# A change to a kernel

A Trainium2 kernel in Tile. Each change is traced through the code before it is run; then its result is given, and at the end why.

## The inputs

From the reference program:

~~~python
D_MODEL = 1024
BATCH = 1
SEQ = 1024
DEPTH = 2
DEC_BATCH = 8
DEC_SEQ = 8
PAST_LEN = 4096
PAGE_SIZE = 128
N_MIXERS = 2
N_ATTN_LAYERS = (DEPTH + 1) // 2
N_RET_LAYERS = DEPTH // 2
PLE_DIM = 256
ROPE_THETA = 10000.0
NORM_EPS = 1e-6
NEG_INF = -1e30
WINDOW = 128
ATTN_HEADS = 16
ATTN_KV_HEADS = 4
ATTN_HEAD_DIM = 64
ATTN_GROUP = ATTN_HEADS // ATTN_KV_HEADS
ATTN_Q_DIM = ATTN_HEADS * ATTN_HEAD_DIM
ATTN_KV_DIM = ATTN_KV_HEADS * ATTN_HEAD_DIM
ATTN_IN_DIM = 2 * ATTN_Q_DIM + 2 * ATTN_KV_DIM
RET_HEADS = 4
RET_QK_DIM = D_MODEL // RET_HEADS
RET_V_DIM = 2 * RET_QK_DIM
RET_VW = RET_HEADS * RET_V_DIM
RET_IN_DIM = 2 * D_MODEL + 2 * RET_VW
RET_CHUNK = 128
kernel_name = 'hybrid_swa_sink_retention_step'
_drawn_inputs = setup_inputs
def setup_inputs(seed: int = 0) -> dict:
    key = jax.random.key(seed)
    ks = jax.random.split(key, 18)
    f32 = jnp.float32
    nrm = lambda k, shape, scale: jax.random.normal(k, shape, f32) * scale
    return {
        'x_prompt': nrm(ks[0], (BATCH, SEQ, D_MODEL), 1.0),
        'x_sample': nrm(ks[1], (DEC_BATCH, DEC_SEQ, D_MODEL), 1.0),
        'cache_k_win': nrm(ks[2], (N_ATTN_LAYERS, DEC_BATCH, WINDOW, ATTN_KV_HEADS, ATTN_HEAD_DIM), 1.0),
        'cache_v_win': nrm(ks[3], (N_ATTN_LAYERS, DEC_BATCH, WINDOW, ATTN_KV_HEADS, ATTN_HEAD_DIM), 1.0),
        'state_ret': nrm(ks[4], (N_RET_LAYERS, DEC_BATCH, RET_HEADS, RET_QK_DIM, RET_V_DIM), 0.1),
        'p_prompt': nrm(ks[5], (DEPTH, BATCH, SEQ, PLE_DIM), 1.0),
        'p_sample': nrm(ks[6], (DEPTH, DEC_BATCH, DEC_SEQ, PLE_DIM), 1.0),
        'pre_norm': 1.0 + nrm(ks[7], (DEPTH, D_MODEL), 0.1),
        'post_norm': 1.0 + nrm(ks[8], (DEPTH, D_MODEL), 0.1),
        'w_in_attn': nrm(ks[9], (N_ATTN_LAYERS, D_MODEL, ATTN_IN_DIM), D_MODEL ** -0.5),
        'attn_sinks': nrm(ks[10], (N_ATTN_LAYERS, ATTN_HEADS), 0.5),
        'w_out_attn': nrm(ks[11], (N_ATTN_LAYERS, ATTN_Q_DIM, D_MODEL), ATTN_Q_DIM ** -0.5),
        'w_in_ret': nrm(ks[12], (N_RET_LAYERS, D_MODEL, RET_IN_DIM), D_MODEL ** -0.5),
        'w_out_ret': nrm(ks[13], (N_RET_LAYERS, RET_VW, D_MODEL), RET_VW ** -0.5),
        'w_ple': nrm(ks[14], (DEPTH, PLE_DIM, D_MODEL), PLE_DIM ** -0.5),
        'w_ple_gate': nrm(ks[15], (DEPTH, D_MODEL, D_MODEL), D_MODEL ** -0.5),
    }
def setup_inputs(seed=0):
    import zlib
    import numpy as np
    out = dict(_drawn_inputs(seed))
    spreads = {}
    factors = {'attn_sinks': 4.782}
    for name, (base, spread) in spreads.items():
        noise = np.random.default_rng([zlib.crc32(name.encode()), seed]).standard_normal(out[name].shape)
        drawn = base * np.exp(spread * noise) if base else spread * noise
        out[name] = __import__('jax').numpy.asarray(drawn.astype(out[name].dtype))
    for name, factor in factors.items():
        out[name] = (out[name] * factor).astype(out[name].dtype)
    return out
~~~

## The kernel

This version passes the check below. Parts that the changes do not touch are left out, as marked.

~~~python
from contextlib import ExitStack
from itertools import chain
import numpy as np
import concourse.bass as bass
import concourse.tile as tile
from concourse import mybir
F32 = mybir.dt.float32
F32R = mybir.dt.float32r
U32 = mybir.dt.uint32
AF = mybir.ActivationFunctionType
ALU = mybir.AluOpType
PSUM = bass.MemoryType.PSUM
DRAM = bass.MemoryType.DRAM
P = 128
D = 1024
KT = 8
TP = 1024
TS = 64
T = TP + TS
NB = 8
EPS = 1e-6
NEG = -1e30
RATE_ATTN, RATE_RET, RATE_RET_OUT = 0.6, 0.245, 0.6
DELAY_ATTN = 3
L0_ORDER = [(x[0], int(x[1])) for x in "g0 q1 q2 g1 q3 g2 g3 p0 p1".split()]
L1_SLOT = 40
CH = [(0, 384), (384, 384), (768, 320)]
def weave(main, fill, rate, due=0.0):
    for w in main:
        due += w * rate
        while due >= 1.0:
            due -= 1.0
            next(fill, None)
def script(main, acts):
    for i, w in enumerate(main):
        for f in acts.get(i, ()):
            f()
        yield w
def drain(gen):
    for _ in gen:
        pass
class Trunk:
    def __init__(self, ctx, tc, io):
        self.tc, self.nc, self.io = tc, tc.nc, io
        nc = self.nc
        self.const = ctx.enter_context(tc.tile_pool(name="const", bufs=1))
        self.apool = ctx.enter_context(tc.tile_pool(name="apool", bufs=8))
        self.wpool = ctx.enter_context(tc.tile_pool(name="wpool", bufs=3))
        self.small = ctx.enter_context(tc.tile_pool(name="small", bufs=4))
        self.dram = ctx.enter_context(tc.tile_pool(name="dram", bufs=1, space=DRAM))
        self.pj = ctx.enter_context(tc.tile_pool(name="pj", bufs=2, space=PSUM))
        self.pa = ctx.enter_context(tc.tile_pool(name="pa", bufs=4, space=PSUM))
        self.next_slot = 0
        self.next_raw = 0
        self.extra = {}
        self.done = set()
        self.raws = []
        self.ready = []
        self.nslots = io["wt"].shape[0]
        def scratch(name, shape):
            return self.dram.tile(shape, F32, name=name)
        self.ident = self.const.tile([P, P], F32, name="ident")
        self.ones = self.const.tile([P, 1], F32, name="ones")
        self.mhalf = self.const.tile([P, 4], F32, name="mhalf")
        self.gains = self.const.tile([P, 32], F32, name="gains")
        self.s_ple = [scratch(f"s_ple{i}", [P, KT, T]) for i in range(2)]
        self.s_k = scratch("s_k", [4, 2, 64, TP])
        self.s_q = scratch("s_q", [4, P, 4, TP])
        self.s_qs = scratch("s_qs", [4, 64, 4, TS])
        self.s_kn = scratch("s_kn", [64, 4, TS])
        self.s_v = scratch("s_v", [4, P, NB, 2, 64])
        self.s_og = scratch("s_og", [KT, P, T])
        self.s_x2 = scratch("s_x2", [P, KT, T])
        self.s_qk1 = scratch("s_qk1", [4, P, 2, 2, T])
        self.s_v1 = scratch("s_v1", [4, 9, P, 512])
        self.s_sg1 = scratch("s_sg1", [4, P, 4, T])
        self.s_og1 = scratch("s_og1", [16, P, T])
        self.s_kk = scratch("s_kk", [4, 8, 4, 8, 256])
        self.s_vv = scratch("s_vv", [4, 8, 4, 8, 512])
        self.s_ya = scratch("s_ya", [P, KT, T])
    def load_raw(self, cuts=1):
        i = self.next_raw
        if i >= self.nslots:
            return
        self.next_raw += 1
        raw = self.wpool.tile([P, 1024], F32, name="wraw", bufs=2)
        self.raws.append(raw)
        for h in range(cuts):
            sl = slice(h * 1024 // cuts, (h + 1) * 1024 // cuts)
            self.nc.sync.dma_start(raw[:, sl], self.io["wt"][i, :, sl])
            yield
    def prep(self, cuts=2):
        if self.next_slot >= self.nslots:
            return
        pool = self.extra.get(self.next_slot, self.wpool)
        self.next_slot += 1
        hi = pool.tile([P, 1024], F32R, name="whi")
        lo = pool.tile([P, 1024], F32R, name="wlo")
        raw = self.raws.pop(0)
        for h in range(cuts):
            sl = slice(h * 1024 // cuts, (h + 1) * 1024 // cuts)
            self.split(hi[:, sl], lo[:, sl], raw[:, sl])
        drain(self.load_raw())
        self.ready.append((hi, lo))
    def slot(self):
        return self.ready.pop(0)
    def mm_t(self, ps, w, wcols, acts, c, start=True, stop=True):
        mm = self.nc.tensor.matmul
        hi, lo = w
        last = len(acts) - 1
        for i, a in enumerate(acts):
            sl = wcols(i)
            mm(ps, hi[:, sl], a[c][:, 0], start=start and i == 0, stop=False)
            mm(ps, hi[:, sl], a[c][:, 1], start=False, stop=False)
            mm(ps, lo[:, sl], a[c][:, 0], start=False, stop=stop and i == last)
    def pair_t(self, acts, evac, single=False, more=False):
        ws = [self.slot(), self.slot()]
        cols = lambda kt: slice(kt * P, kt * P + P)
        for c, (c0, n) in enumerate(CH):
            ps = self.pj.tile([P, 2, 512], F32, name="pj")
            for j in range(2):
                self.mm_t(ps[:, j, :n], ws[j], cols, acts, c)
                if c == 2 or more and j == 0:
                    self.prep()
                if single and c == 2:
                    evac(c, ps[:, j:j + 1, :n], c0, n, j)
                elif j:
                    evac(c, ps[:, :, :n], c0, n)
                yield n / 100
    def quad_t(self, acts, evac, late=False):
        ws = [self.slot() for _ in range(len(self.ready))]
        cols = lambda kt: slice(kt * P, kt * P + P)
        for c, (c0, n) in enumerate(CH):
            for pr in range(2):
                ps = self.pj.tile([P, 2, 512], F32, name="pj")
                for j in range(2):
                    if len(ws) <= pr * 2 + j:
                        ws.append(self.slot())
                    self.mm_t(ps[:, j, :n], ws[pr * 2 + j], cols, acts, c)
                    if c == 2 and not (late and pr * 2 + j == 1):
                        self.prep()
                    if j:
                        evac(pr, c, ps[:, :, :n], c0, n)
                    yield n / 100
    def sample_cols(self, pool, acts, name="samp", bufs=1):
        samp = pool.tile([P, KT, P], F32R, name=name, bufs=bufs)
        for kt in range(KT):
            self.nc.vector.tensor_copy(samp[:, kt, :].rearrange("p (h t) -> p h t", h=2), acts[kt][2][:, :, 256:320].bitcast(F32))
        return samp
    def group_n(self, acts, samp, evac):
        ws = self.slot(), self.slot()
        mm = self.nc.tensor.matmul
        def product(i, o, kt, start, stop):
            w = ws[kt // 4]
            sl = slice(kt % 4 * 256, kt % 4 * 256 + 256)
            if i < 8:
                c, o0 = i // 3, i % 3 * P
                hi = acts[kt][c][:, 0, o0:o0 + P]
                lo = acts[kt][c][:, 1, o0:o0 + P]
                mm(o, hi, w[0][:, sl], start=start, stop=False)
                mm(o, hi, w[1][:, sl], start=False, stop=False)
                mm(o, lo, w[0][:, sl], start=False, stop=stop)
            else:
                both = samp()[:, kt, :]
                mm(o, both, w[0][:, sl], start=start, stop=False)
                mm(o, both, w[1][:, sl], start=False, stop=stop)
        last = self.pj.tile([P, 2, 512], F32, name="pj")
        banks = [self.pa.tile([P, 512], F32, name="pa") for _ in range(3)] + [last[:, 0], last[:, 1]]
        outs = [banks[i // 2][:, i % 2 * 256:i % 2 * 256 + 256] for i in range(9)]
        for kt in range(KT):
            for i in range(3):
                product(i, outs[i], kt, kt == 0 and i % 2 == 0, kt == KT - 1 and i % 2 == 1)
        for i in range(3):
            yield 2.6
        for i in range(3, 9):
            for kt in range(KT):
                product(i, outs[i], kt, kt == 0 and i % 2 == 0, kt == KT - 1 and (i % 2 == 1 or i == 8))
                if i == 8 and kt % 4 == 3:
                    self.prep()
            yield 2.6
            for j in {5: range(3), 8: range(3, 9)}.get(i, ()):
                evac(j, outs[j])
    def group_v(self, acts, samp, evac):
        ws = [self.slot() for _ in range(4)]
        mm = self.nc.tensor.matmul
        for i in range(9):
            if i % 2 == 0:
                ps = self.pj.tile([P, 2, 512], F32, name="pj")
            o = ps[:, i % 2]
            for kt in range(KT):
                w = ws[kt // 2]
                sl = slice(kt % 2 * 512, kt % 2 * 512 + 512)
                first, last = kt == 0, kt == KT - 1
                if i < 8:
                    c, o0 = i // 3, i % 3 * P
                    hi = acts[kt][c][:, 0, o0:o0 + P]
                    lo = acts[kt][c][:, 1, o0:o0 + P]
                    mm(o, hi, w[0][:, sl], start=first, stop=False)
                    mm(o, hi, w[1][:, sl], start=False, stop=False)
                    mm(o, lo, w[0][:, sl], start=False, stop=last)
                else:
                    both = samp()[:, kt, :]
                    mm(o, both, w[0][:, sl], start=first, stop=False)
                    mm(o, both, w[1][:, sl], start=False, stop=last)
                    if kt in (1, 7):
                        self.prep()
                if kt % 4 == 3:
                    if last:
                        evac(i, o)
                    yield 2.6
    def rms_cols(self, sq, n, r):
        nc = self.nc
        ps = self.pa.tile([P, 512], F32, name="pa")
        for j, s in enumerate([0, P, n - P]):
            nc.tensor.matmul(ps[:, j:j + 1], sq[:, s:s + P], self.ones, start=j == 0, stop=j == 2)
        v = self.small.tile([P, 3], F32, name="nv")
        nc.vector.tensor_scalar(out=v, in0=ps[:, 0:3], scalar1=1.0 / D, scalar2=EPS, op0=ALU.mult, op1=ALU.add)
        nc.gpsimd.tensor_tensor(out=r, in0=v, in1=self.mhalf[:, 0:3], op=ALU.pow)
    def rms_rows(self, n, r):
        bc = self.pa.tile([P, 512], F32, name="pa")
        for j in range(3):
            w = min(P, n - j * P)
            self.nc.tensor.matmul(bc[:, j * P:j * P + w], r[:, j:j + 1].broadcast_to([P, P]),
                                  self.ident[:, P - w:P], start=j == 0, stop=j == 2)
        return bc
    def norm_cols(self, c, sq):
        self.rms_cols(sq, CH[c][1], self.rcol[:, c, :])
        if c == 2:
            self.nc.vector.tensor_copy(self.rsamp, self.rcol[64:128, 2, 2:3])
    def norm_rows(self, c):
        nc = self.nc
        c0, n = CH[c]
        bc = self.rms_rows(n, self.rcol[:, c, :])
        nc.scalar.copy(self.rbc[:, 0, c0:c0 + n], bc[:, :n])
        for t in range(2):
            tab = self.cs[:, t, c0:c0 + n]
            nc.vector.tensor_tensor(out=tab, in0=tab, in1=bc[:, :n], op=ALU.mult)
        self.done.add(("rows", c))
    def norm_tiles(self, pool, which):
        self.cs = pool.tile([P, 2, T], F32, name="cs", bufs=1)
        self.rbc = pool.tile([P, 1, T], F32, name="rbc", bufs=1)
        self.rcol = pool.tile([P, 3, 3], F32, name="rcol", bufs=1)
        self.rsamp = pool.tile([TS, 1], F32, name="rsamp", bufs=1)
        self.nc.sync.dma_start(self.cs, self.io["rope"][which].rearrange("t p c -> p t c"))
    def scaled_split(self, acts, kt, c, x, gcol):
        g = self.gains[:, gcol + kt:gcol + kt + 1]
        hi, lo = acts[kt][c][:, 0], acts[kt][c][:, 1]
        self.nc.scalar.activation(hi, x, AF.Copy, scale=g)
        self.nc.vector.scalar_tensor_tensor(out=lo, in0=x, scalar=g, in1=hi.bitcast(F32), op0=ALU.mult, op1=ALU.subtract)
    def split(self, hi, lo, x):
        self.nc.scalar.copy(hi, x)
        self.nc.vector.tensor_tensor(out=lo, in0=x, in1=hi.bitcast(F32), op=ALU.subtract)
    def empty_acts(self):
        return [[None] * 3 for _ in range(KT)]
    def new_acts(self):
        acts = self.empty_acts()
        for c, (_, n) in enumerate(CH):
            for kt in range(KT):
                acts[kt][c] = self.apool.tile([P, 2, n], F32R, name=f"act{c}")
        return acts
    def ple_parts(self, layer, pool, raw, tags):
        acts = [[], []]
        for c, (c0, n) in enumerate(CH):
            t = pool.tile([P, 2, 2, n], F32R, name=tags[c][0], bufs=tags[c][1])
            x = raw.tile([P, 2, 384], F32, name="praw", bufs=1)[:, :, :n]
            self.nc.sync.dma_start(x, self.io["pT"][layer, :, :, c0:c0 + n])
            self.split(t[:, :, 0], t[:, :, 1], x)
            for k in range(2):
                acts[k].append(t[:, k])
        return acts
    def ple(self, layer, pool, acts):
        nc = self.nc
        for s in range(2):
            w = self.slot()
            for pr2 in range(2):
                for c, (c0, n) in enumerate(CH):
                    ps = self.pj.tile([P, 2, 512], F32, name="pj")
# ... lines 278 to 282 left out
                    st = pool.tile([P, 2, 384], F32, name="rp_a", bufs=3)[:, :, :n]
# ... lines 284 to 287 left out
    def rope(self, pool, ps, n, c0):
        nc = self.nc
        ta = pool.tile([P, 2, 384], F32, name="rp_a", bufs=3)[:, :, :n]
        tb = pool.tile([P, 2, 384], F32, name="rp_b", bufs=1)[:, :, :n]
        nc.vector.tensor_tensor(out=ta, in0=ps, in1=self.cs[:, 0:1, c0:c0 + n].broadcast_to([P, 2, n]), op=ALU.mult)
        nc.vector.tensor_tensor(out=tb, in0=ps, in1=self.cs[:, 1:2, c0:c0 + n].broadcast_to([P, 2, n]), op=ALU.mult)
        nc.vector.tensor_tensor(out=ta[:, 0, :], in0=ta[:, 0, :], in1=tb[:, 1, :], op=ALU.subtract)
        nc.vector.tensor_tensor(out=ta[:, 1, :], in0=ta[:, 1, :], in1=tb[:, 0, :], op=ALU.add)
        return ta
    def silu2(self, pool, out, ps, c0, n):
        nc = self.nc
        g = pool.tile([P, 2, 384], F32, name="rp_b", bufs=1)[:, :, :n]
        nc.vector.tensor_tensor(out=g, in0=ps, in1=self.rbc[:, :, c0:c0 + n].broadcast_to([P, 2, n]), op=ALU.mult)
        t = pool.tile([P, 2, 384], F32, name="rp_a", bufs=3)[:, :, :n]
        nc.scalar.activation(t, g, AF.Tanh, scale=0.5)
        nc.vector.scalar_tensor_tensor(out=out, in0=t, scalar=1.0, in1=g, op0=ALU.add, op1=ALU.mult)
    def start(self, l0):
        nc, tc = self.nc, self.tc
        with tc.tile_pool(name="st", bufs=1) as pool:
# ... lines 307 to 309 left out
            xs = [pool.tile([P, KT, n], F32, name=f"x{c}", bufs=1) for c, (_, n) in enumerate(CH)]
            def load_x(c, a, b):
                c0, n = CH[c]
                nc.sync.dma_start(xs[c][:, a:b, :], self.io["xT"][:, a:b, c0:c0 + n])
# ... lines 314 to 331 left out
            def split_x(c):
                for kt in range(KT):
                    self.scaled_split(acts, kt, c, xs[c][:, kt, :], 0)
            def squares(c):
                x = xs[c]
                for h in range(2):
                    nc.scalar.activation(x[:, 4 * h:4 * h + 4, :], x[:, 4 * h:4 * h + 4, :], AF.Square)
                for w in (4, 2, 1):
                    nc.vector.tensor_tensor(out=x[:, 0:w, :], in0=x[:, 0:w, :], in1=x[:, w:2 * w, :], op=ALU.add)
# ... lines 341 to 349 left out
    def attn_const(self, pool):
        nc = self.nc
        self.mask = pool.tile([P, 2, P], F32, name="mask", bufs=1)
        nc.sync.dma_start(self.mask, self.io["mask"])
        self.older = pool.tile([P, P], U32, name="older", bufs=1)
        nc.sync.dma_start(self.older, self.io["older"])
        self.smask = pool.tile([P, 2, 192], F32, name="smask", bufs=1)
        nc.sync.dma_start(self.smask, self.io["smask"])
        sink = pool.tile([P, 20], F32, name="sink", bufs=1)
        nc.sync.dma_start(sink, self.io["sinks"])
        self.nsink = pool.tile([P, 20], F32, name="nsink", bufs=1)
        nc.vector.tensor_scalar(out=self.nsink, in0=sink, scalar1=-1.0, scalar2=None, op0=ALU.mult)
        self.sink8 = pool.tile([P, 20], F32, name="sink8", bufs=1)
        nc.vector.tensor_scalar(out=self.sink8, in0=sink, scalar1=8.0, scalar2=None, op0=ALU.mult)
    def attn_k(self, pool, acts):
        nc = self.nc
        def evac(c, ps, c0, n):
# ... lines 367 to 369 left out
            hl = pool.tile([P, 2, 2, 384], F32R, name="qk_hl")
            self.split(hl[:, 0, :, :m], hl[:, 1, :, :m], r[:, :, :m])
            for k in range(4):
                nc.gpsimd.dma_start(self.s_k[k, :, :, c0:c0 + m].rearrange("a (f r) t -> r (a f) t", f=2),
                                    hl[k * 32:k * 32 + 32, :, :, :m].bitcast(F32).rearrange("r a f t -> r (a f) t"))
            if c == 2:
# ... lines 376 to 378 left out
                for lo, rows, dst in ((128, P, "p"), (256, TS, "s")):
                    pt = self.pa.tile([P, 512], F32, name="pa")
                    for half in range(2):
                        nc.tensor.transpose(pt[:rows, half * P:(half + 1) * P], r[:, half, lo:lo + rows], self.ident)
                    kn = pool.tile([P, 4, 2, 32], F32, name="knat" + dst, bufs=1)
# ... lines 384 to 390 left out
    def sample_rows(self, out, ps, tmp):
        nc = self.nc
        nc.scalar.copy(tmp, ps[64:128, :])
        nc.vector.tensor_tensor(out=out, in0=ps[0:64, :], in1=tmp, op=ALU.add)
        nc.vector.tensor_scalar(out=out, in0=out, scalar1=self.rsamp, scalar2=None, op0=ALU.mult)
    def attn_v(self, pool, kvp, acts):
        nc = self.nc
        self.vnew = pool.tile([TS, 256], F32, name="vnew", bufs=1)
        def evac(i, ps):
            r = self.rcol[:, i // 3, i % 3:i % 3 + 1]
            if i < 8:
                st = kvp.tile([P, 4, 2, 64], F32R, name="v_hl", bufs=7)
# ... lines 403 to 408 left out
            if i == 7:
                vn = kvp.tile([P, 256], F32, name="v_out", bufs=2)
                nc.scalar.activation(vn, ps, AF.Copy, scale=r)
                nc.gpsimd.dma_start(self.io["vwp"], vn)
            if i == 8:
                sh = kvp.tile([TS, 256], F32, name="v_out", bufs=2)
# ... lines 415 to 417 left out
        def samp():
            if self.samp is None:
                self.samp = self.sample_cols(pool, acts, "qk_hl", 2)
            return self.samp
        self.samp = None
        yield from self.group_n(acts, samp, evac)
    def attn_q(self, pool, acts, kv):
        nc = self.nc
        def evac_q(c, ps, c0, n):
            r = self.rope(pool, ps, n, c0)
            m = min(n, TP - c0)
            hl = pool.tile([P, 2, 2, 384], F32R, name="qk_hl")
            self.split(hl[:, 0, :, :m], hl[:, 1, :, :m], r[:, :, :m])
            for h in range(4):
                nc.gpsimd.dma_start(self.s_q[kv, :, h, c0:c0 + m].rearrange("(j r) t -> r j t", j=4),
# ... lines 433 to 439 left out
    def attn_g(self, pool, acts, kv):
        def evac_g(c, ps, c0, n):
            s = pool.tile([P, 2, 384], F32, name="sg", bufs=4)
            self.silu2(pool, s[:, :, :n], ps, c0, n)
            self.sg[kv, c] = s
            self.done.add(("sg", kv, c))
        yield from self.pair_t(acts, evac_g)
    def softmax_tail(self, s, groups, mx, nsink):
        nc = self.nc
        nm = self.small.tile([P, 4, 1], F32, name="nm")[:, :groups]
        nc.vector.scalar_tensor_tensor(out=nm[:, :, 0], in0=mx, scalar=-0.125, in1=nsink, op0=ALU.mult, op1=ALU.min)
        den = self.small.tile([P, 4], F32, name="den")[:, :groups]
        for h in range(groups):
            nc.scalar.activation(s[:, h, :], s[:, h, :], AF.Exp, bias=nm[:, h, :], scale=0.125, accum_out=den[:, h:h + 1])
        rd = self.small.tile([P, 4, 1], F32, name="rd")[:, :groups]
        nc.vector.reciprocal(out=rd[:, :, 0], in_=den)
        return rd
    def attn_load(self, pool, kv, n, u):
        nc = self.nc
        if n < NB:
            u["q"] = pool.tile([P, 4, P], F32R, name="qst", bufs=2)
            nc.sync.dma_start(u["q"].bitcast(F32), self.s_q[kv, :, :, n * P:(n + 1) * P])
            w = u["w"] = 256 if n else 128
            u["k"] = pool.tile([P, 2, 256], F32R, name="kwin", bufs=2)
# ... lines 464 to 466 left out
            u["v"] = pool.tile([P, 2, 64], F32R, name="vst", bufs=7)
# ... lines 468 to 470 left out
        if kv == 0 and bg == 0:
            self.knT = pool.tile([64, 4, TS], F32, name="knT", bufs=1)
            nc.sync.dma_start(self.knT, self.s_kn)
        if bg == 0:
            ql = pool.tile([P, 4, P], F32R, name="qst", bufs=2)[:64, :, :TS].bitcast(F32)
            nc.sync.dma_start(ql, self.s_qs[kv])
            self.qsm = pool.tile([64, 8, 32], F32, name="qsm", bufs=1)
# ... lines 478 to 480 left out
        u["ck"] = pool.tile([64, 4, P], F32, name="ckT", bufs=2)
        nc.sync.dma_start(u["ck"], self.io["ckT"][kv, :, bg * 4:bg * 4 + 4])
        u["cv"] = pool.tile([P, 4, 64], F32, name="cv", bufs=2)
        nc.sync.dma_start(u["cv"], self.io["cv"][kv, :, bg * 4:bg * 4 + 4])
    def attn_scores(self, pool, kv, n, u):
        nc = self.nc
        mm = nc.tensor.matmul
        mx = self.small.tile([P, 4], F32, name="mx")
        flat = pool.tile([P, 4 * (P + 1)], F32, name="s_sb", bufs=3)
# ... lines 490 to 492 left out
        if n < NB:
# ... lines 494 to 497 left out
            for pr in range(2):
                ps = self.pa.tile([P, 512], F32, name="pa")
# ... lines 500 to 515 left out
        else:
            bg, qt = n - NB, u["q"]
            ps = self.pa.tile([P, 512], F32, name="pa")
# ... lines 519 to 529 left out
    def attn_turn(self, pool, kv, n, u):
# ... lines 531 to 533 left out
        if n < NB:
            pt = self.pa.tile([P, 512], F32, name="pa")
            for h in range(4):
                tr(pt[:, h * P:(h + 1) * P], s[:, h, :], self.ident)
            p = pool.tile([P, 2, 512], F32R, name="pth", bufs=2)
            self.split(p[:, 0], p[:, 1], pt)
            vt = u["v"]
            u["p"] = [(vt, p)]
            if n:
                old = self.vold
                dt = pool.tile([P, 2, 64], F32, name="dvt", bufs=1)
                nc.gpsimd.tensor_tensor(out=dt, in0=old.bitcast(F32), in1=vt.bitcast(F32), op=ALU.subtract)
                d = pool.tile([P, 64], F32, name="dv", bufs=1)
                nc.gpsimd.tensor_tensor(out=d, in0=dt[:, 0, :], in1=dt[:, 1, :], op=ALU.add)
                dv = pool.tile([P, 2, 64], F32R, name="dvs", bufs=2)
                nc.gpsimd.tensor_copy(dv[:, 0, :], d)
                nc.gpsimd.tensor_tensor(out=dv[:, 1, :], in0=d, in1=dv[:, 0, :].bitcast(F32), op=ALU.subtract)
                m = pool.tile([P, 2, 512], F32R, name="ptm", bufs=1)
# ... lines 552 to 556 left out
        else:
            pt = self.pa.tile([P, 512], F32, name="pa")
            tr(pt[:, 0:P], s[:, 0, 0:P], self.ident)
            tr(pt[:64, P:2 * P], s[:, 0, P:192], self.ident)
            pc = u["p"] = pool.tile([P, 2, P], F32, name="pts", bufs=1)
            nc.scalar.copy(pc[:, 0], pt[:, 0:P])
            nc.scalar.copy(pc[:64, 1], pt[:64, P:2 * P])
    def attn_values(self, pool, kv, n, u):
        nc = self.nc
        mm = nc.tensor.matmul
        pv = self.pa.tile([P, 512], F32, name="pa")
        og = pool.tile([P, 2, P], F32, name="og", bufs=2)
        if n < NB:
# ... lines 570 to 573 left out
            ob = pool.tile([64, 512], F32, name="ob", bufs=1)
# ... lines 575 to 622 left out
    def layer0(self, pool, acts):
        tc = self.tc
        self.attn_const(pool)
        with tc.tile_pool(name="l0att", bufs=2) as att:
            drain(self.attn_q(pool, acts, 0))
            self.sg = {}
            def rest():
                for what, i in L0_ORDER:
                    if what == "q":
                        yield from self.attn_q(pool, acts, i)
                    elif what == "g":
                        yield from self.attn_g(pool, acts, i)
                    else:
                        yield from self.ple(i, pool, self.ple_parts(i, pool, att, [("qk_hl", 2), ("qk_hl", 2), ("cs", 1)]))
# ... lines 637 to 642 left out
    def load_acts(self, acts, src, k0, c):
        c0, n = CH[c]
        for kt in range(KT):
            acts[kt][c] = self.apool.tile([P, 2, n], F32R, name=f"act{c}")
            self.nc.sync.dma_start(acts[kt][c][:, 1].bitcast(F32), src[k0 + kt, :, c0:c0 + n])
    def split_acts(self, acts, c):
        for a in acts:
            self.split(a[c][:, 0], a[c][:, 1], a[c][:, 1].bitcast(F32))
    def out_proj(self, pool, acts, ys, sqacc, add=None):
        nc = self.nc
        def evac_pair(pr):
            def evac(c, ps, c0, n):
                y = [ys[pr * 2 + j][:, c0:c0 + n] for j in range(2)]
                for j in range(2):
                    if add is None:
                        nc.scalar.copy(y[j], ps[:, j, :])
                    else:
                        if j == 0:
                            a = pool.tile([P, 2, 384], F32, name="yadd")[:, :, :n]
                            nc.sync.dma_start(a, add[:, pr * 2:pr * 2 + 2, c0:c0 + n])
                            self._a = a
                        nc.vector.tensor_tensor(out=y[j], in0=ps[:, j, :], in1=self._a[:, j, :], op=ALU.add)
                    self.square_into(pool, sqacc, y[j], c0, n, pr == 0 and j == 0)
# ... lines 666 to 670 left out
    def square_into(self, pool, sqacc, y, c0, n, first):
        nc = self.nc
        if first:
            nc.scalar.activation(sqacc[:, c0:c0 + n], y, AF.Square)
        else:
            t = pool.tile([P, 384], F32, name="sqt")[:, :n]
            nc.scalar.activation(t, y, AF.Square)
            nc.vector.tensor_tensor(out=sqacc[:, c0:c0 + n], in0=sqacc[:, c0:c0 + n], in1=t, op=ALU.add)
    def resid_cols(self, pool, sqacc, c, xsrc):
        c0, n = CH[c]
        xr = pool.tile([P, KT, 384], F32, name="xres", bufs=1)[:, :, :n]
        self.nc.sync.dma_start(xr, xsrc[:, :, c0:c0 + n])
        r = self.small.tile([P, 3], F32, name="nr")
        self.rms_cols(sqacc[:, c0:c0 + n], n, r)
        return xr, r
    def resid_rows(self, pool, ys, acts, gcol, c, xr, r):
        nc = self.nc
        c0, n = CH[c]
        bc = self.rms_rows(n, r)
        for kt in range(KT):
            y = ys[kt][:, c0:c0 + n]
            t = pool.tile([P, 384], F32, name="rt")[:, :n]
            nc.vector.scalar_tensor_tensor(out=t, in0=y, scalar=self.gains[:, gcol + kt:gcol + kt + 1],
                                           in1=bc[:, :n], op0=ALU.mult, op1=ALU.mult)
            nc.vector.tensor_tensor(out=y, in0=t, in1=xr[:, kt, :], op=ALU.add)
            self.split(acts[kt][c][:, 0], acts[kt][c][:, 1], y)
    def out_and_gate(self, pool, proj, gate, ys, sqacc, gcol, xsrc, more):
        x1 = self.new_acts()
        held = {}
        def cols(c):
            held[c] = self.resid_cols(pool, sqacc, c, xsrc)
        def rows(c):
            self.resid_rows(pool, ys, x1, gcol, c, *held[c])
        acts = {16: [lambda: cols(0)], 17: [lambda: rows(0)], 20: [lambda: cols(1)], 21: [lambda: rows(1)],
                24: [lambda: cols(2)], 25: [lambda: rows(2)]}
        for i, fs in more.items():
            acts.setdefault(i, []).extend(fs)
        drain(script(chain(proj, gate(x1)), acts))
    def gate(self, pool, layer, acts, ys, sqacc, dst):
        nc = self.nc
        def evac_pair(pr):
            def evac(c, ps, c0, n, f=0):
                w = ps.shape[1]
                f += pr * 2
                pe = pool.tile([P, 2, 384], F32, name="pleh")[:, :w, :n]
                nc.sync.dma_start(pe, self.s_ple[layer][:, f:f + w, c0:c0 + n])
                t = pool.tile([P, 2, 384], F32, name="ple_st")[:, :w, :n]
# ... lines 718 to 731 left out
    def middle(self, l1):
        tc = self.tc
        with tc.tile_pool(name="mid", bufs=2) as pool, tc.tile_pool(name="w4", bufs=1) as wx:
            self.extra = {S + 5: wx for S in (self.next_slot - 1, self.next_slot + 3)}
            ys = [pool.tile([P, T], F32, name="ys", bufs=8) for _ in range(KT)]
            sqacc = pool.tile([P, T], F32, name="sqacc", bufs=1)
# ... lines 738 to 744 left out
            def parts(c):
                if not held:
                    held["h"] = self.new_acts()
                c0, n = CH[c]
                for kt in range(KT):
                    self.scaled_split(held["h"], kt, c, ys[kt][:, c0:c0 + n], 16)
            def cols(c):
                self.norm_cols(c, sq[:, CH[c][0]:CH[c][0] + CH[c][1]])
# ... lines 753 to 756 left out
        self.after = {0: [lambda: self.norm_rows(1)], 1: [lambda: cols(2)], 2: [lambda: self.norm_rows(2)]}
        return held["h"]
    def ret_const(self, pool):
        nc = self.nc
        self.rdec = pool.tile([P, 6, 4], F32, name="rdec", bufs=1)
        nc.sync.dma_start(self.rdec, self.io["rdec"])
        self.qpad = pool.tile([P, 2, 2, 4, 32], F32, name="qpad", bufs=1)
        nc.gpsimd.memset(self.qpad, 0.0)
        self.kpad = pool.tile([P, 4, P], F32R, name="kpad", bufs=1)
        nc.gpsimd.memset(self.kpad.bitcast(F32), 0.0)
        self.asamp = [pool.tile([TS, P], F32R, name=f"asamp{i}", bufs=1) for i in range(2)]
        for a in self.asamp:
            nc.gpsimd.memset(a.bitcast(F32), 0.0)
    def ret_qkv(self, pool, acts, h):
        nc = self.nc
        for which in range(2):
            def evac(c, ps, c0, n):
                r = self.rope(pool, ps, n, c0)
                nc.gpsimd.dma_start(self.s_qk1[h, :, which, :, c0:c0 + n], r)
            yield from self.pair_t(acts, evac, more=which)
        def evac_v(i, ps):
            st = pool.tile([P, 2, 384], F32, name="rp_a", bufs=3).rearrange("p a b -> p (a b)")[:, :512]
            if i < 8:
                nc.scalar.activation(st, ps, AF.Copy, scale=self.rcol[:, i // 3, i % 3:i % 3 + 1])
                nc.gpsimd.dma_start(self.s_v1[h, i], st)
            else:
                sh = pool.tile([P, 2, 384], F32, name="rp_b", bufs=1).rearrange("p a b -> p (a b)")[:64, :512]
                self.sample_rows(st[:64], ps, sh)
                nc.gpsimd.dma_start(self.s_v1[h, 8, 0:64], st[:64])
            self.done.add(("v1", h, i))
        yield from self.group_v(acts, lambda: self.samp, evac_v)
    def ret_g(self, pool, acts, h):
        nc = self.nc
        for g in range(2):
            def evac_g(c, ps, c0, n):
                s = pool.tile([P, 2, 384], F32, name="rp_a", bufs=3)[:, :, :n]
                self.silu2(pool, s, ps, c0, n)
                nc.gpsimd.dma_start(self.s_sg1[h, :, 2 * g:2 * g + 2, c0:c0 + n], s)
                if g:
                    self.done.add(("sg1", h, c))
            yield from self.pair_t(acts, evac_g)
    def groupnorm(self, pool, o, rows, h, col):
        nc = self.nc
        st = self.small.tile([P, 6], F32, name="bst")[:rows]
        nc.vector.bn_stats(out=st, in_=o)
        mv = self.small.tile([P, 2], F32, name="bmv")[:rows]
        nc.vector.bn_aggr(out=mv, in_=st)
        v = self.small.tile([P, 1], F32, name="bv")[:rows]
        nc.vector.tensor_scalar(out=v, in0=mv[:, 1:2], scalar1=self.rdec[:rows, col + 1, h:h + 1], scalar2=EPS,
                                op0=ALU.mult, op1=ALU.add)
        r = self.small.tile([P, 1], F32, name="br")[:rows]
        nc.gpsimd.tensor_tensor(out=r, in0=v, in1=self.mhalf[:rows, 0:1], op=ALU.pow)
        nc.vector.tensor_scalar(out=r, in0=r, scalar1=self.rdec[:rows, col, h:h + 1], scalar2=None, op0=ALU.mult)
        on = pool.tile([P, 512], F32, name="on", bufs=2)[:rows]
        nc.vector.tensor_scalar(out=on, in0=o, scalar1=mv[:, 0:1], scalar2=r, op0=ALU.subtract, op1=ALU.mult)
        return on
    def ret_gate(self, pool, on, rows, sg, h, t0):
        nc = self.nc
        pt = self.pa.tile([P, 512], F32, name="pa")
        for e in range(4):
            nc.tensor.transpose(pt[:, e * rows:(e + 1) * rows], on[:, e * P:(e + 1) * P], self.ident[:rows, :rows])
        og = sg
        nc.vector.scalar_tensor_tensor(out=og, in0=pt[:, 0:4 * rows].rearrange("p (e t) -> p e t", e=4), scalar=0.5,
                                       in1=sg, op0=ALU.mult, op1=ALU.mult)
        nc.gpsimd.dma_start(self.s_og1[4 * h:4 * h + 4, :, t0:t0 + rows].rearrange("e p t -> p e t"), og)
        self.done.add(("og1", h, t0 // P))
    def ret_load(self, pool, h, i, n):
        nc = self.nc
        t0 = i * P
        qk = pool.tile([P, 2, 2, P], F32, name="qk1", bufs=2)[:, :, :, :n]
        nc.sync.dma_start(qk, self.s_qk1[h, :, :, :, t0:t0 + n])
        v = pool.tile([P, 512], F32R, name="vl1", bufs=3)[:n]
        nc.sync.dma_start(v.bitcast(F32), self.s_v1[h, i, 0:n])
        return qk, v
    def ret_load_g(self, pool, h, i, n):
        sg = pool.tile([P, 4, P], F32, name="sgl", bufs=2)[:, :, :n]
        self.nc.sync.dma_start(sg, self.s_sg1[h, :, :, i * P:i * P + n])
        return sg
    def split_v(self, pool, v, n):
        vh = pool.tile([P, 512], F32R, name="vh1", bufs=2)[:n]
        self.split(vh, v, v.bitcast(F32))
        return vh, v
    def inner_a(self, pool, qk, n, mask):
        nc = self.nc
        pa = self.pa.tile([P, 512], F32, name="pa")[:n, :n]
        for k in range(2):
            nc.tensor.matmul(pa, qk[:, 1, k, :], qk[:, 0, k, :], start=k == 0, stop=k == 1)
        am = pool.tile([P, P], F32, name="am", bufs=1)[:n, :n]
        nc.vector.tensor_tensor(out=am, in0=pa, in1=mask, op=ALU.mult)
        ah = pool.tile([P, P], F32R, name="amh", bufs=2)[:n, :n]
        al = pool.tile([P, P], F32R, name="aml", bufs=2)[:n, :n]
        self.split(ah, al, am)
        return ah, al
    def k_nat(self, pool, qk, n, dec):
        nc = self.nc
        pk = self.pa.tile([P, 512], F32, name="pa")
        for k in range(2):
            nc.tensor.transpose(pk[:n, k * P:(k + 1) * P], qk[:, 1, k, :], self.ident)
        kh = pool.tile([P, 256], F32R, name="kh1", bufs=2)[:n]
        kl = pool.tile([P, 256], F32R, name="kl1", bufs=2)[:n]
        nc.scalar.activation(kh, pk[:n, 0:256], AF.Copy, scale=dec)
        nc.vector.scalar_tensor_tensor(out=kl, in0=pk[:n, 0:256], scalar=dec, in1=kh.bitcast(F32),
                                       op0=ALU.mult, op1=ALU.subtract)
        return kh, kl
    def ret_in(self, pool, h, c, u):
        qk, v = u["in"]
        u["a"] = self.inner_a(pool, qk, P, self.rmask)
        u["k"] = self.k_nat(pool, qk, P, self.rdec[:, 0, h:h + 1])
        u["v"] = self.split_v(pool, v, P)
        if c:
            qh = pool.tile([P, 2, P], F32R, name="qh1", bufs=2)
            ql = pool.tile([P, 2, P], F32R, name="ql1", bufs=2)
            self.split(qh, ql, qk[:, 0])
            u["q"] = qh, ql
    def ret_mid(self, pool, h, c, u):
# ... lines 872 to 875 left out
        po = u["o"] = self.pa.tile([P, 512], F32, name="pa")
# ... lines 877 to 886 left out
        if c == 0:
            self.state = pool.tile([P, 2, 512], F32, name="S", bufs=1)
        s = self.state
        if c < NB - 1:
            sh = pool.tile([P, 2, 512], F32R, name="Sh", bufs=1)
            sl = pool.tile([P, 2, 512], F32R, name="Sl", bufs=1)
            self.state_parts = sh, sl
        for k in range(2):
            pd = self.pa.tile([P, 512], F32, name="pa")
# ... lines 896 to 904 left out
            if c < NB - 1:
                self.split(sh[:, k], sl[:, k], s[:, k])
        if c == NB - 1:
            nc.gpsimd.dma_start(self.io["srp"][h].rearrange("(k p) e -> p k e", p=P), s)
    def ret_sample_in(self, pool, h, u):
# ... lines 910 to 913 left out
        pa = self.pa.tile([P, 512], F32, name="pa")[:n, :n]
        for k in range(2):
            nc.tensor.matmul(pa, qk[:, 1, k, :], by_j(qk[:, 0, k, :]), start=k == 0, stop=k == 1)
        am = pool.tile([P, P], F32, name="am", bufs=1)[:n, :n]
# ... lines 918 to 932 left out
    def ret_sample_load(self, pool, h, i, u):
# ... lines 934 to 937 left out
        u["s0"] = pool.tile([P, 4, 512], F32, name="s0", bufs=1)
# ... lines 939 to 943 left out
        if k == 0:
            u["vs"] = pool.tile([P, 512], F32R, name="vst1", bufs=1)
            nc.sync.dma_start(u["vs"].bitcast(F32), self.s_vv[h, b:b + 4].rearrange("b j l c -> (b j l) c"))
    def ret_sample_step(self, pool, h, i, u):
# ... lines 948 to 951 left out
        if i == 0:
            u["o"] = self.pa.tile([P, 512], F32, name="pa")
# ... lines 954 to 963 left out
        for j in range(4):
            pd = self.pa.tile([P, 512], F32, name="pa")
# ... lines 966 to 971 left out
    def ret_sample_gate(self, pool, on, h):
        nc = self.nc
        sg = self.ret_load_g(pool, h, 8, TS)
        pt = self.pa.tile([P, 512], F32, name="pa")
        for e in range(4):
            nc.tensor.transpose(pt[:, e * P:(e + 1) * P], on[:, e * P:(e + 1) * P], self.ident)
        rows = pt.rearrange("p (e j x) -> p e j x", e=4, j=4)
        for g in range(2):
            dst = sg[:, :, 32 * g:32 * g + 32].rearrange("p e (j l) -> p e j l", j=4)
            nc.vector.tensor_tensor(out=dst, in0=rows[:, :, :, 8 * g:8 * g + 8], in1=dst, op=ALU.mult)
        nc.gpsimd.dma_start(self.s_og1[4 * h:4 * h + 4, :, TP:T].rearrange("e p t -> p e t"), sg)
    def ret_units(self, pool):
# ... lines 984 to 987 left out
        for i in range(-1, n + 2):
# ... lines 989 to 1006 left out
            if 0 <= i < n:
                h, c, u = units[i]
                if c == 0:
                    self.rmask = pool.tile([P, P], F32, name="rmask", bufs=2)
                    self.nc.sync.dma_start(self.rmask, self.io["rmask"][:, h, :])
                    self.rsmask = pool.tile([TS, TS], F32, name="rsmask", bufs=1)
# ... lines 1013 to 1024 left out
    def layer1(self, acts):
        tc = self.tc
        with tc.tile_pool(name="l1", bufs=2) as pool:
# ... lines 1028 to 1032 left out
            def rest():
                for h in range(4):
                    yield from self.ret_g(pool, acts, h)
                    if h < 3:
                        yield from self.ret_qkv(pool, acts, h + 1)
# ... lines 1038 to 1044 left out
    def half_out(self, pool, acts):
        nc = self.nc
        for pr in range(4):
            def evac(c, ps, c0, n):
                st = pool.tile([P, 2, 384], F32, name="rp_a", bufs=3)[:, :, :n]
                nc.scalar.copy(st, ps)
                nc.gpsimd.dma_start(self.s_ya[:, pr * 2:pr * 2 + 2, c0:c0 + n], st)
            yield from self.pair_t(acts, evac)
    def finish(self):
        tc = self.tc
        with tc.tile_pool(name="fin", bufs=2) as pool, tc.tile_pool(name="w4", bufs=1) as wx:
            self.extra = {S + 5: wx for S in (self.next_slot - 1, self.next_slot + 3)}
            ys = [pool.tile([P, T], F32, name="ys", bufs=8) for _ in range(KT)]
            sqacc = pool.tile([P, T], F32, name="sqacc", bufs=1)
# ... lines 1059 to 1065 left out
    def run(self):
        tc = self.tc
        with tc.tile_pool(name="l0", bufs=2) as l0:
            acts = self.start(l0)
            self.layer0(l0, acts)
        with tc.tile_pool(name="l1n", bufs=1) as l1n:
            h = self.middle(l1n)
            self.layer1(h)
        self.finish()
def weight_slots(inp):
    slots = []
    def t_slots(w):
        kd, cols = w.shape
        a = w.reshape(KT, P, cols // P, P).transpose(2, 1, 0, 3)
        return list(a.reshape(cols // P, P, KT * P))
    def n_slots(w):
        a = w.reshape(2, 4, P, 256).transpose(0, 2, 1, 3)
        return list(a.reshape(2, P, 1024))
    def v_slots(w):
        return list(w.reshape(4, 2, P, 512).transpose(0, 2, 1, 3).reshape(4, P, 1024))
    def ple_slots(w):
        a = w.reshape(2, P, 2, 512).transpose(2, 1, 0, 3)
        return list(a.reshape(2, P, 1024))
    def halves(w, heads):
        return w.reshape(D, heads, 2, 32).transpose(0, 2, 1, 3).reshape(D, heads * 64)
# ... lines 1091 to 1093 left out
    slots += t_slots(halves(w0[:, 0:256], 4))
    for what, i in L0_ORDER:
        if what == "q":
            slots += t_slots(halves(w0[:, i * 256:i * 256 + 256], 4))
# ... lines 1098 to 1113 left out
def tables():
# ... lines 1115 to 1117 left out
    for i, half in enumerate((32, 128)):
        inv = (10000.0 ** (-np.arange(half, dtype=f64) / half)).astype(f32)
        ang = (pos[None, :] * inv[:, None]).astype(f64)
        rope[i, 0] = np.tile(np.cos(ang).astype(f32), (P // half, 1))
        rope[i, 1] = np.tile(np.sin(ang).astype(f32), (P // half, 1))
# ... lines 1123 to 1159 left out
    ck, cv = inp["cache_k_win"][0], inp["cache_v_win"][0]
# ... lines 1161 to 1174 left out
OUTS = {
# ... lines 1176 to 1183 left out
def kernel(**inputs):
# ... lines 1185 to 1189 left out
    for name, a in arrays.items():
        io[name] = nc.dram_tensor(name, a.shape, mybir.dt.from_np(a.dtype), kind="ExternalInput").ap()
    for name, shape in OUTS.items():
        io[name] = nc.dram_tensor(name, shape, F32, kind="ExternalOutput").ap()
# ... lines 1194 to 1206 left out
~~~

## The check

Each version is built for the chip and then run in the instruction-level simulator with its race detector on. The run must end, and the outputs must be finite and agree with the reference within bounds. A version can fail by a data race, a semaphore race, a deadlock, NaN or inf, wrong values, a read of memory that it has not written, or a refusal by the build. The simulator fills memory that was never written with NaN and refuses most reads of bytes that still belong to an earlier tile. Tile gives a tile its slot at its first write; tiles of one tag take their slots in the order in which the code first writes them, while other ready work may be reordered; a deadlock over slots is found when the kernel is built.

## Change 1, to the kernel above

~~~diff
--- before.py
+++ after.py
@@ -22,7 +22,7 @@
 NEG = -1e30
 RATE_ATTN, RATE_RET, RATE_RET_OUT = 0.6, 0.245, 0.6
 DELAY_ATTN = 3
-L0_ORDER = [(x[0], int(x[1])) for x in "g0 q1 q2 g1 q3 g2 g3 p0 p1".split()]
+L0_ORDER = [(x[0], int(x[1])) for x in "g0 q1 g1 q2 g2 p0 q3 g3 p1".split()]
 L1_SLOT = 40
 CH = [(0, 384), (384, 384), (768, 320)]
 def weave(main, fill, rate, due=0.0):
~~~

### Trace

1. The diff has one hunk, which replaces the string behind `L0_ORDER`. Old order: g0 q1 q2 g1 q3 g2 g3 p0 p1. New order: g0 q1 g1 q2 g2 p0 q3 g3 p1. No shape or constant changes. The order touches the weight slots, and the first-write order of tags `pj`, `qk_hl`, `rp_a`, `rp_b`, `sg`, `praw` and `cs`.

2. Do the weights still meet their products? `weight_slots` loops `for what, i in L0_ORDER`, and `rest()` loops over the same list. The q branch is printed and the g and p branches are left out. Both sides take their order from one list, so on the printed lines the slots move with their consumers. The counts stay 2 slots for each `pair_t` and 2 for each `ple` (`for s in range(2): w = self.slot()`). Where `prep` is called inside `ple` is left out.

3. Gates moved earlier: `sg` has `bufs=4` and each `attn_g` makes three tiles. g0 takes slots 0, 1 and 2, and g1 chunk 0 takes slot 3. g1 chunk 1 then needs the g0 chunk 0 tile freed by the kv 0 units. Previously q2 stood between g0 and g1. The units that read `sg` draw on q0, k, v and g0, all produced before g1, so nothing printed makes those inputs depend on g1. The interleaving in `attn_units` and `layer0` is left out, so this place stays open as a secondary risk.

4. The p0 entry calls `self.ple_parts(i, pool, att, [("qk_hl", 2), ("qk_hl", 2), ("cs", 1)])`. Inside it, `t = pool.tile([P, 2, 2, n], F32R, name=tags[c][0], bufs=tags[c][1])`. Chunks 0 and 1 borrow `qk_hl`. Chunk 2, n = 320, takes tag `cs` with one buffer and needs 2*2*320*4 = 5120 bytes.

5. Who else owns tag `cs`? `norm_tiles` has `self.cs = pool.tile([P, 2, T], F32, name="cs", bufs=1)`, 2*1088*4 = 8704 bytes, the rope table. Its call for layer 0 is in left-out lines of `start`. The table must outlive the pool `st`, because `attn_q` runs in `layer0` and calls `rope`, which reads `self.cs`. `run` opens only `l0` around both calls, and it passes `l0` to `layer0`, where `ple_parts` receives it as `pool`. The constant pools declared in `Trunk` hold other things, and `norm_tiles` takes a pool argument. So the table and the PLE chunk share the single `cs` slot of `l0`.

6. Is the table still needed when p0 comes? Old order: the last rope of layer 0 is in q3, and g2 and g3 use `self.rbc` in `silu2`, never `self.cs`. p0 therefore began after the final reader. New order: p0 precedes q3. `evac_q` for q3 runs `r = self.rope(pool, ps, n, c0)`, and its first two instructions read `self.cs[:, 0:1, ...]` and `self.cs[:, 1:2, ...]` for chunks 0, 1 and 2. Those are readers of the old tile traced after the new tile's write.

7. Could the PLE chunk get its slot anyway? A tile's release depends on all of its accessors, so the old `cs` is freed only after the three q3 ropes. The PLE chunk 2 split (`self.split(t[:, :, 0], t[:, :, 1], x)`) is that slot's next first write and must wait for this release.

8. Could q3 be reordered ahead of p0 to escape? p0 runs `for pr2 ... for c ...` with a `pj` tile for each chunk, `bufs=2`. Its third `pj` tile is for chunk 2, whose product takes the chunk 2 activations held in the blocked `cs` tile. The q3 pair also allocates `pj`, and tiles of one tag are first written in code order. q3's `pj` tiles thus come after p0's chunk 2 tile. The cycle is: PLE chunk 2 split, waiting on release of the rope table, waiting on q3 rope, waiting on q3 product, waiting on p0's `pj` tile for chunk 2, waiting on the PLE chunk 2 split. Nothing in it depends on timing.

9. Remaining places. `qk_hl` for q3 follows the two p0 chunks and would be freed after p0's products, the same cycle again. p1 at the end would take `cs` from p0's tile, with no rope in between. `praw` is written and read inside each `ple_parts` pass. These add no earlier fault.

10. Weighing: the `sg` pressure of step 3 is only possible, while the `cs` cycle is certain on every schedule. A stale read of the table would be the alternative, but release waits for every accessor, so the slot allocation stalls before any run. The forecast is a deadlock over slots, found at build.

Verdict before the run: it deadlocks (chance of passing: 3 in 100).

### Result

The version deadlocked.

~~~text
DeadlockException: Deadlock detected!
Tile act0_5184 (needed by I-5185, InstDMACopy from kernel.py::647) is waiting for a slot of tag 'act0' (without tag= or offset=, a tile's tag is its name) of pool 'apool' (bufs=8); all of that tag's slots are held by act0_130, act0_131, act0_132, act0_133, act0_134, act0_135, act0_136, act0_137.
Tile act1_5200 (needed by I-5201, InstDMACopy from kernel.py::647) is waiting for a slot of tag 'act1' (without tag= or offset=, a tile's tag is its name) of pool 'apool' (bufs=8); all of that tag's slots are held by act1_138, act1_139, act1_140, act1_141, act1_142, act1_143, act1_144, act1_145.
Tile act2_5216 (needed by I-5217, InstDMACopy from kernel.py::647) is waiting for a slot of tag 'act2' (without tag= or offset=, a tile's tag is its name) of pool 'apool' (bufs=8); all of that tag's slots are held by act2_146, act2_147, act2_148, act2_149, act2_150, act2_151, act2_152, act2_153.
Tile praw_4624 (needed by I-4625, InstDMACopy from kernel.py::266) is waiting for a slot of tag 'praw' (without tag= or offset=, a tile's tag is its name) of pool 'l0att' (bufs=1); all of that tag's slots are held by praw_3247.
Tile cs_3246 (needed by I-3249, InstTensorCopy from kernel.py::251) is waiting for a slot of tag 'cs' (without tag= or offset=, a tile's tag is its name) of pool 'l0' (bufs=1); all of that tag's slots are held by cs_123.
Tile whi_3428 (needed by I-3430, InstTensorCopy from kernel.py::251) is waiting for a slot of tag 'whi' (without tag= or offset=, a tile's tag is its name) of pool 'wpool' (bufs=3); all of that tag's slots are held by whi_2753, whi_3099, whi_3180.
Tile wraw_3434 (needed by I-3435, InstDMACopy from kernel.py::90) is waiting for a slot of tag 'wraw' (without tag= or offset=, a tile's tag is its name) of pool 'wpool' (bufs=2); all of that tag's slots are held by wraw_3105, wraw_3186.
[cut]
~~~

## Trying a fix

Steps 5 to 8 found this: `cs_3246`, the chunk 2 tile of p0, waits for the one `cs` slot, held by the rope table `cs_123`. The listing is cut. The last rope must precede p0; swapping p0 and q3 supplies that without another buffer.

~~~diff
--- before.py
+++ after.py
@@ -23,5 +23,5 @@
 RATE_ATTN, RATE_RET, RATE_RET_OUT = 0.6, 0.245, 0.6
 DELAY_ATTN = 3
-L0_ORDER = [(x[0], int(x[1])) for x in "g0 q1 g1 q2 g2 p0 q3 g3 p1".split()]
+L0_ORDER = [(x[0], int(x[1])) for x in "g0 q1 g1 q2 g2 q3 p0 g3 p1".split()]
 L1_SLOT = 40
 CH = [(0, 384), (384, 384), (768, 320)]
~~~

All q3 ropes now precede p0's write of `cs`, and g3 reads only `rbc`, so the table can be released. Weight slots follow the same list, p0 stays before g3, and no tile grows. The remaining risks are four `sg` slots for earlier gates and q2 coming one entry later than in the kernel above, with the unit interleaving left out. The likely outcome is a pass. Chance of passing: 77 in 100.

The patched version passed the check.

The patched version passes, so the `cs` cycle is gone; it was not run on a chip. The swap cures the fault and gives up only p0's place before q3. "The last rope must precede p0" holds only while p0 borrows `cs`. The risks named q2 alone as later than in the kernel above, but q3 and g3 also come one entry later. The interleaving was left out, so those risks were guesses.

## Why change 1 failed

The deciding rule, slot release after all accessors together with code order within a tag, comes from Tile's stated behaviour. The message confirms the wait and its holder; its printed part does not name `pj`. Before the change, p0 and p1 ended the order, so every rope had read the table before `cs` was reused.

On a chip. The build stops while the instructions are being ordered, so no program exists and nothing reaches a chip.

The trace in hindsight. Step 6 decided it, and step 8 closed the cycle through `pj`. That p0's chunk 2 product reads the `cs` tile is inferred there, since the product lines of `ple` are left out. Step 1 is too wide: on the printed lines the tiles of `sg`, `praw` and `cs` keep their order within each tag, and only their place among the tiles of other tags moves. Two clauses of step 9 fail. It says that no rope lies between p0's `cs` tile and p1's, but the failing order is p0 q3 g3 p1. It also calls `qk_hl` "the same cycle again", but `evac_q` calls `rope` before it makes `hl`, and three `rp_a` slots can hold the three results, so the table's release does not wait for `qk_hl`. `ple` makes `rp_a` tiles too, and q3's come after them in code order, so q3's ropes wait on p0 there as well as through `pj`. The forecast rests on neither. Step 5 inferred the table's pool because the `norm_tiles` call is left out, and the message confirms it. Step 2 rested partly on left-out branches of `weight_slots`; the patched version reorders the same list and supports it. Step 3's doubt about `sg` is settled, since the patched version keeps `g0 q1 g1 q2 g2` and passes.

To carry over. When stages are reordered and one stage borrows another tile's tag with no slot to spare, check whether every use of the tile whose slot it takes comes before the borrower's first write. If one comes later, follow its inputs and the other shared tags to see whether it must wait for the borrower.
